# A change to a kernel

A Trainium2 kernel in Tile for eight cores. Each change is traced through the code before it is run; then its result is given, and at the end why.

## The reference

~~~python
import jax, jax.numpy as jnp
from jax import lax
import numpy as np
D_MODEL = 2048
BATCH = 1
SEQ = 256
DEPTH = 1
CHUNK = 64
N_LEFT_CHUNKS = 8
BAND = (N_LEFT_CHUNKS + 1) * CHUNK
ATT_WIDTH = D_MODEL // 2
ATT_HEADS = 8
ATT_HEAD_DIM = ATT_WIDTH // ATT_HEADS
MAX_REL = 128
REL_SIZE = 2 * MAX_REL + 1
GRN_WIDTH = D_MODEL - ATT_WIDTH
GRN_HEADS = 8
GRN_KEY_DIM = GRN_WIDTH // GRN_HEADS
GRN_VAL_DIM = GRN_WIDTH // GRN_HEADS
MIX_WIDTH = ATT_WIDTH + GRN_WIDTH
IN_COLS = 3 * ATT_WIDTH + 4 * GRN_WIDTH
D_FF = -(-8 * D_MODEL // (3 * 256)) * 256
EPS = 1e-6
kernel_name = "hybrid_chunk_attn_hgrn2_block"
def rmsnorm(x, gain):
    xf = x.astype(jnp.float32)
    y = xf * lax.rsqrt(jnp.mean(xf * xf, axis=-1, keepdims=True) + EPS)
    return (y * gain.astype(jnp.float32)).astype(x.dtype)
def chunk_band_attention(q, k, v, rel_bias):
    B, S, H, Dh = q.shape
    n_chunks = S // CHUNK
    qc = q.reshape(B, n_chunks, CHUNK, H, Dh)
    pad = ((0, 0), (N_LEFT_CHUNKS * CHUNK, 0), (0, 0), (0, 0))
    kp = jnp.pad(k, pad).reshape(B, n_chunks + N_LEFT_CHUNKS, CHUNK, H, Dh)
    vp = jnp.pad(v, pad).reshape(B, n_chunks + N_LEFT_CHUNKS, CHUNK, H, Dh)
    band_idx = jnp.arange(n_chunks)[:, None] + jnp.arange(N_LEFT_CHUNKS + 1)[None, :]
    kb = kp[:, band_idx].reshape(B, n_chunks, BAND, H, Dh)
    vb = vp[:, band_idx].reshape(B, n_chunks, BAND, H, Dh)
    scores = jnp.einsum('bcqhd,bckhd->bhcqk', qc, kb,
                        preferred_element_type=jnp.float32) * (Dh ** -0.5)
    dist = N_LEFT_CHUNKS * CHUNK + jnp.arange(CHUNK)[:, None] - jnp.arange(BAND)[None, :]
    rel_idx = jnp.clip(dist, -MAX_REL, MAX_REL) + MAX_REL
    bias = rel_bias.astype(jnp.float32)[:, rel_idx]
    scores = scores + bias[None, :, None]
    key_chunk = (jnp.arange(n_chunks)[:, None] - N_LEFT_CHUNKS
                 + jnp.arange(BAND)[None, :] // CHUNK)
    valid = key_chunk >= 0
    scores = jnp.where(valid[None, None, :, None, :], scores, jnp.finfo(jnp.float32).min)
    p = jax.nn.softmax(scores, axis=-1).astype(v.dtype)
    out = jnp.einsum('bhcqk,bckhd->bcqhd', p, vb)
    return out.reshape(B, S, H, Dh)
def hgrn2_mixer(q_raw, f_raw, i_val, g_raw, lb, gnorm_gain):
    B, S, _ = q_raw.shape
    n_chunks = S // CHUNK
    dtype = q_raw.dtype
    q = jax.nn.silu(q_raw.astype(jnp.float32))
    lbf = lb.astype(jnp.float32)
    f = lbf + (1.0 - lbf) * jax.nn.sigmoid(f_raw.astype(jnp.float32))
    k = 1.0 - f
    shp_k = (B, n_chunks, CHUNK, GRN_HEADS, GRN_KEY_DIM)
    q = q.reshape(shp_k)
    k = k.reshape(shp_k)
    b = jnp.cumsum(jnp.log(f).reshape(shp_k), axis=2)
    b_last = b[:, :, -1:]
    v = i_val.astype(jnp.float32).reshape(B, n_chunks, CHUNK, GRN_HEADS, GRN_VAL_DIM)
    q_dec = q * jnp.exp(b)
    a = jnp.einsum('bcthk,bcshk->bchts', q_dec, k * jnp.exp(-b))
    causal = jnp.tril(jnp.ones((CHUNK, CHUNK), dtype=bool))
    a = jnp.where(causal, a, 0.0)
    o_intra = jnp.einsum('bchts,bcshv->bcthv', a, v)
    u = jnp.einsum('bcshk,bcshv->bchkv', k * jnp.exp(b_last - b), v)
    decay = jnp.exp(b_last[:, :, 0])
    def step(state, inp):
        u_c, d_c = inp
        return d_c[..., None] * state + u_c, state
    s0 = jnp.zeros((B, GRN_HEADS, GRN_KEY_DIM, GRN_VAL_DIM), jnp.float32)
    _, s_start = lax.scan(step, s0, (jnp.swapaxes(u, 0, 1), jnp.swapaxes(decay, 0, 1)))
    s_start = jnp.swapaxes(s_start, 0, 1)
    o_inter = jnp.einsum('bcthk,bchkv->bcthv', q_dec, s_start)
    o = (o_intra + o_inter).reshape(B, S, GRN_HEADS, GRN_VAL_DIM)
    o = o * lax.rsqrt(jnp.mean(o * o, axis=-1, keepdims=True) + EPS) * gnorm_gain.astype(jnp.float32)
    o = o.reshape(B, S, GRN_HEADS * GRN_VAL_DIM) * jax.nn.silu(g_raw.astype(jnp.float32))
    return o.astype(dtype)
def setup_float32(seed: int = 0) -> dict:
    key = jax.random.key(0)
    ks = jax.random.split(key, 16)
    f32 = jnp.float32
    x = jax.random.normal(ks[0], (BATCH, SEQ, D_MODEL), f32)
    norm1_gain = 1.0 + 0.02 * jax.random.normal(ks[1], (DEPTH, D_MODEL), f32)
    w_in = jax.random.normal(ks[2], (DEPTH, D_MODEL, IN_COLS), f32) * D_MODEL ** -0.5
    rel_bias = 0.1 * jax.random.normal(ks[3], (DEPTH, ATT_HEADS, REL_SIZE), f32)
    lower_bounds = 0.1 * jax.random.normal(ks[4], (DEPTH + 1, GRN_WIDTH), f32)
    grn_norm_gain = 1.0 + 0.02 * jax.random.normal(ks[5], (DEPTH, GRN_VAL_DIM), f32)
    attn_out_gain = 1.0 + 0.02 * jax.random.normal(ks[6], (DEPTH, ATT_WIDTH), f32)
    w_out = jax.random.normal(ks[7], (DEPTH, MIX_WIDTH, D_MODEL), f32) * MIX_WIDTH ** -0.5
    norm2_gain = 1.0 + 0.02 * jax.random.normal(ks[8], (DEPTH, D_MODEL), f32)
    w_gate = jax.random.normal(ks[9], (DEPTH, D_MODEL, D_FF), f32) * D_MODEL ** -0.5
    w_up = jax.random.normal(ks[10], (DEPTH, D_MODEL, D_FF), f32) * D_MODEL ** -0.5
    w_down = jax.random.normal(ks[11], (DEPTH, D_FF, D_MODEL), f32) * D_FF ** -0.5
    final_gain = 1.0 + 0.02 * jax.random.normal(ks[12], (D_MODEL,), f32)
    return {"x": x, "norm1_gain": norm1_gain, "w_in": w_in, "rel_bias": rel_bias,
            "lower_bounds": lower_bounds, "grn_norm_gain": grn_norm_gain,
            "attn_out_gain": attn_out_gain, "w_out": w_out, "norm2_gain": norm2_gain,
            "w_gate": w_gate, "w_up": w_up, "w_down": w_down, "final_gain": final_gain}
def reference_float32(x, norm1_gain, w_in, rel_bias, lower_bounds, grn_norm_gain, attn_out_gain,
              w_out, norm2_gain, w_gate, w_up, w_down, final_gain):
    B, S, _ = x.shape
    lb_all = jnp.cumsum(jax.nn.softmax(lower_bounds.astype(jnp.float32), axis=0), axis=0)
    for l in range(DEPTH):
        h = rmsnorm(x, norm1_gain[l])
        proj = h @ w_in[l]
        o1 = ATT_WIDTH
        q_a = proj[..., 0:o1].reshape(B, S, ATT_HEADS, ATT_HEAD_DIM)
        k_a = proj[..., o1:2 * o1].reshape(B, S, ATT_HEADS, ATT_HEAD_DIM)
        v_a = proj[..., 2 * o1:3 * o1].reshape(B, S, ATT_HEADS, ATT_HEAD_DIM)
        base = 3 * ATT_WIDTH
        q_r = proj[..., base:base + GRN_WIDTH]
        f_r = proj[..., base + GRN_WIDTH:base + 2 * GRN_WIDTH]
        i_r = proj[..., base + 2 * GRN_WIDTH:base + 3 * GRN_WIDTH]
        g_r = proj[..., base + 3 * GRN_WIDTH:base + 4 * GRN_WIDTH]
        attn = chunk_band_attention(q_a, k_a, v_a, rel_bias[l]).reshape(B, S, ATT_WIDTH)
        attn = rmsnorm(attn, attn_out_gain[l])
        rec = hgrn2_mixer(q_r, f_r, i_r, g_r, lb_all[l], grn_norm_gain[l])
        mixed = jnp.concatenate([attn, rec.astype(attn.dtype)], axis=-1)
        x = x + (mixed @ w_out[l]).astype(x.dtype)
        h2 = rmsnorm(x, norm2_gain[l])
        ff = jax.nn.silu(h2 @ w_gate[l]) * (h2 @ w_up[l])
        x = x + (ff @ w_down[l]).astype(x.dtype)
    return rmsnorm(x, final_gain)
_drawn_inputs = setup_float32
def setup_float32(seed=0):
    import zlib
    import numpy as np
    out = dict(_drawn_inputs(seed))
    spreads = {}
    factors = {'lower_bounds': 8.0,
     'grn_norm_gain': 6.814,
     'attn_out_gain': 4.566,
     'norm2_gain': 4.718,
     'final_gain': 2.903}
    for name, (base, spread) in spreads.items():
        noise = np.random.default_rng([zlib.crc32(name.encode()), seed]).standard_normal(out[name].shape)
        drawn = base * np.exp(spread * noise) if base else spread * noise
        out[name] = __import__('jax').numpy.asarray(drawn.astype(out[name].dtype))
    for name, factor in factors.items():
        out[name] = (out[name] * factor).astype(out[name].dtype)
    return out
def setup_inputs():
    return {k: jnp.asarray(v).astype(jnp.bfloat16) for k, v in setup_float32(0).items()}
def reference(**inputs):
    out = reference_float32(**{k: v.astype(jnp.float32) for k, v in inputs.items()})
    return jax.tree.map(lambda v: v.astype(jnp.bfloat16), out)
~~~

## The kernel

This version passes the check below. Parts that the changes do not touch are left out, as marked.

~~~python
import concourse.bass as bass
from concourse import mybir
BF = mybir.dt.bfloat16
F32 = mybir.dt.float32
U8 = mybir.dt.uint8
ACT = mybir.ActivationFunctionType
ALU = mybir.AluOpType
AXX = mybir.AxisListType.X
EPS = 1e-6
G8 = [list(range(8))]
A8 = ("core_a", "core_b", "hbm")
SCALE = 128 ** -0.5
# ... lines 13 to 25 left out
def kernel(tc, ins, outs):
    nc = tc.nc
    with tc.sbuf_pool(name="sb", bufs=1) as sb:
        with tc.manual_schedule():
            _body(tc, nc, ins, outs, sb)
def _body(tc, nc, ins, outs, sb):
    with tc.psum_pool(name="ps", bufs=1) as pp:
        _stages(tc, nc, ins, outs, sb, pp)
def _stages(tc, nc, ins, outs, sb, pp):
# ... lines 35 to 40 left out
    def T(name, shape, dt=BF, tag=None):
        return sb.tile(shape, dt, name=name, **({"tag": tag} if tag else {}))
    V, A, P, PE, SP = nc.vector, nc.scalar, nc.gpsimd, nc.tensor, nc.sync
    wm = T("wm", [128, 512])
    V.memset(wm[:].bitcast(F32), 0.0)
    def warm(n, wj=None):
        wb = bank(j=wj)
        for _ in range(n):
            PE.matmul(wb[:], lhsT=wm[:, 0:128], rhs=wm[:], start=True, stop=True)
    warm(5)
    inflight = []
    def load(out, in_, depth=4, after=(), eng=SP):
        i_ = eng.dma_start(out=out, in_=in_).ins
        deps = [d for d in after]
        if depth and len(inflight) >= depth:
            deps.append(inflight[-depth])
        for d in deps:
            tc.add_manual_dep(i_, d.name, SYNC, reason="load pacing")
        inflight.append(i_)
        return i_
    x = ins["x"][0]
    xs = T("xs", [128, 2, 2048])
    xsf = xs[:].rearrange("p h c -> p (h c)")
    xv = x.rearrange("(h p) c -> p h c", p=128)
    for c in range(4):
        load(xs[:, :, c * 512:(c + 1) * 512], xv[:, :, c * 512:(c + 1) * 512], depth=0)
    pid = SP.partition_id()
    par = pid % 2
    pr = pid // 2
    wv = ins["w_in"][0].rearrange("(k p) c -> p k c", p=128)
# ... lines 71 to 75 left out
    col = [SP.snap(tbase[r] + qoff[r]) for r in range(3)]
    gcol = SP.snap(pid * 128 + 6144)
    owncol = SP.snap(pid * 256)
    def load_win(r, k0, k1, **kw):
        load(win[r][:, k0:k1, :], wv[:, k0:k1, bass.ds(col[r], 256)], **kw)
    A.preload_act_table_set("natural_log_exp_and_others")
    g1r = T("g1r", [16, 128])
    A.dma_start(out=g1r[:], in_=ins["norm1_gain"][0].rearrange("(k p) -> k p", p=128))
    apid = A.partition_id()
    acol = A.snap((4096 - (apid % 2) * 1024) + ((apid // 2 + 3) % 4) * 256)
    for c in range(4):
        load(win[0][:, 4 * c:4 * c + 4, :], wv[:, 4 * c:4 * c + 4, bass.ds(acol, 256)], depth=0, eng=A)
    identf = T("identf", [128, 128], F32)
    P.memset(identf[:], 0.0)
    P.affine_select(out=identf[:], in_=identf[:], compare_op=ALU.not_equal, fill=1.0, base=0,
                    pattern=[[-1, 128]], channel_multiplier=1)
    ident = T("ident", [128, 128])
    V.tensor_copy(ident[:], identf[:])
    rext = nc.dram_tensor("rext", [512], BF)
    rb = ins["rel_bias"][0]
    P.dma_start(out=rext[0:257].rearrange("(o c) -> o c", o=1), in_=rb[0:1, 0:257])
    P.dma_start(out=rext[257:512].rearrange("(c o) -> c o", o=1), in_=rb[0:1, 256:257].broadcast_to([255, 1]))
    lbr = T("lbr", [128, 2])
    P.dma_start(out=lbr[:], in_=ins["lower_bounds"].rearrange("r p -> p r"))
    gn = T("gn", [128, 1])
    P.dma_start(out=gn[:], in_=ins["grn_norm_gain"].rearrange("o p -> p o"))
    ag = T("ag", [128, 1])
    P.dma_start(out=ag[:], in_=ins["attn_out_gain"].rearrange("o p -> p o"))
    g2 = T("g2", [128, 2])
    P.dma_start(out=g2[:], in_=ins["norm2_gain"][0].rearrange("(b p) -> p b", p=128))
    fg = T("fg", [128, 256])
    P.dma_start(out=fg[:], in_=ins["final_gain"][:].rearrange("(o c) -> o c", o=1).broadcast_to([128, 256]))
    anti = T("anti", [128, 128])
    P.memset(anti[:], 0.0)
    P.affine_select(out=anti[:], in_=anti[:], compare_op=ALU.not_equal, fill=1.0, base=-127,
                    pattern=[[1, 128]], channel_multiplier=1)
    cmf = T("cmf", [128, 128], F32)
    P.memset(cmf[:], 1.0)
    P.affine_select(out=cmf[:], in_=cmf[:], compare_op=ALU.is_ge, fill=0.0, base=0,
                    pattern=[[1, 128]], channel_multiplier=-1)
    ones = T("ones", [128, 128])
    V.memset(ones[:], 1.0)
    ones8 = T("ones8", [8, 128], F32)
    V.memset(ones8[:], 1.0)
    epsb = T("epsb", [128, 1], F32)
    V.memset(epsb[:], EPS)
    g1p = bank(BF)
    PE.transpose(g1p[:, 0:16], g1r[:], ident[0:16, 0:16])
    g1 = T("g1", [128, 16], F32)
    V.tensor_copy(g1[:], g1p[:, 0:16])
    sndb = T("sndb", [128, 3, 8, 256])
    rcvb = T("rcvb", [128, 3072], F32)
    snd = [sndb[:, 0], sndb[:, 0], sndb[:, 1]]
    rcv2 = [rcvb[:, 1024 * r:1024 * r + 1024].bitcast(BF).rearrange("p (s t) -> p s t", s=8) for r in range(2)]
    rcv = [rcv2[0], rcv2[0], rcv2[1]]
    for r in (0, 2):
        P.memset(snd[r].rearrange("p s t -> p (s t)").bitcast(F32), 0.0)
    hk = T("hk", [128, 2, 128])
    for b in range(2):
        src = rext[1 + 128 * b:1 + 128 * b + 128]
        P.dma_start(out=hk[:, b, :], in_=bass.AP(tensor=src.tensor, offset=src.offset, ap=[[1, 128], [1, 128]]))
    def rsqrt_mean(out, in_, n, tmp):
        p = out.shape[0]
        A.activation(tmp, in_, ACT.Ln, bias=epsb[0:p, :], scale=1.0 / n)
        A.activation(out, tmp, ACT.Exp, scale=-0.5)
    vpid = V.partition_id()
    vpr = vpid // 2
    vq = [V.snap(((vpr + 3 - r) % 4) * 2) for r in range(3)]
    ppid = P.partition_id()
    pp1 = P.snap(((ppid // 2 + 2) % 4) * 2)
    vp = [V.snap(((vpr + r + 1) % 4) * 2) for r in range(3)]
    xt = T("xt", [128, 16, 256])
    xo = T("xo", [128, 2, 2, 128], F32)
    junk = xo[:, 0].rearrange("p b t -> p (b t)").bitcast(BF)
    loc = [None] + [T(f"loc{r}", [128, 2, 256]) for r in (1, 2)]
    mx = [T(f"mx{h}", [128, 2, 128]) for h in range(2)]
    mall = [T(f"mall{h}", [128, 8, 2, 128]) for h in range(2)]
    sa = [T(f"sa{h}", [1, 128], F32) for h in range(2)]
    saall = [T(f"saall{h}", [8, 128], F32) for h in range(2)]
    x2g = [T(f"x2g{h}", [128, 2, 128]) for h in range(2)]
    h2b = T("h2b", [128, 2, 8, 2, 128])
    h2 = [h2b[:, h] for h in range(2)]
    sx = [T(f"sx{h}", [1, 128], F32) for h in range(2)]
    sxall = [T(f"sxall{h}", [8, 128], F32) for h in range(2)]
    sndf = sndb[:].rearrange("p r s t -> p (r s t)")
# ... lines 161 to 170 stand in the diff
    wgu = T("wgu", [128, 16, 2, 704])
    gv = ins["w_gate"][0].rearrange("(k p) c -> p k c", p=128)
    uv = ins["w_up"][0].rearrange("(k p) c -> p k c", p=128)
    wl = xsf[:, 0:2048].rearrange("p (k c) -> p k c", k=16)
    wd = winb[:].rearrange("p r k c -> p (r k c)").rearrange("p (r b c) -> p r b c", r=8, b=6)
    dv = ins["w_down"][0].rearrange("(r q) c -> r q c", q=704)
    def load_gu(c0, c1, **kw):
# ... lines 178 to 185 stand in the diff
            kw = {"rearrange": pattern} if a2a else {"repeat": pattern}
            inc = cc.remote_dma_broadcast_einops(dst, src, remote_sem=s, **kw)
            return (s, inc, dst)
        def recv(tok):
            cc.wait_inc(tok[0], tok[1], acquire=[tok[2]])
        ss1 = T("ss1", [128, 2, 4], F32)
        pj = [None] * 3
        def proj(r, k0, k1):
            if k0 == 0:
                pj[r] = bank()
            for k in range(k0, k1):
                for b in range(2):
                    PE.matmul(pj[r][:, b * 256:(b + 1) * 256], lhsT=win[r][:, k, b * 128:(b + 1) * 128],
                              rhs=xt[:, k, :], start=(k == 0 and b == 0), stop=(k == 15), skip_group_check=True)
        for c in range(4):
            pt = bank(BF)
            ptv = pt[:].rearrange("p (k h t) -> p k h t", k=4, h=2)
            for k in range(4):
# ... lines 204 to 221 stand in the diff
        rs1 = T("rs1", [128, 2], F32)
        s1t = T("s1t", [128, 2], F32)
        rsqrt_mean(rs1[:], s1[:], 2048, s1t[:])
        mq = T("mq", [1, 128])
        V.memset(mq[:], 0.0)
        V.memset(mq[:, 0:64], 1.0)
        mk = T("mk", [1, 128])
        V.memset(mk[:], 0.0)
        V.memset(mk[:, 64:128], -1e30)
        cm = T("cm", [128, 256], U8)
        for h in range(2):
            V.tensor_copy(cm[:, 128 * h:128 * h + 128], cmf[:])
            V.memset(cm[0:64, 128 * h + 64:128 * h + 128], 0)
        cmask = T("cmask", [128, 256], F32)
        V.memset(cmask[:], 1.0)
        for c in range(4):
            V.memset(cmask[:, 64 * c:64 * c + 1], 0.0)
        at = T("at", [128, 2, 128])
        V.memset(at[:], 0.0)
        lbe = T("lbe", [128, 4], F32)
        V.tensor_tensor(lbe[:, 0:1], lbr[:, 1:2], lbr[:, 0:1], op=ALU.subtract)
        A.activation(lbe[:, 0:1], lbe[:, 0:1], ACT.Exp)
        V.tensor_scalar(lbe[:, 0:1], lbe[:, 0:1], 1.0, None, op0=ALU.add)
        V.reciprocal(lbe[:, 1:2], lbe[:, 0:1])
        V.tensor_scalar(lbe[:, 2:3], lbe[:, 1:2], -1.0, 1.0, op0=ALU.mult, op1=ALU.add)
        gnf = T("gnf", [128, 1], F32)
        V.tensor_copy(gnf[:], gn[:])
        agf = T("agf", [128, 1], F32)
        V.tensor_copy(agf[:], ag[:])
        g2f = T("g2f", [128, 2], F32)
        V.tensor_copy(g2f[:], g2[:])
        proj(1, 0, 8)
        proj(1, 8, 16)
        rbp = bank()
        for h in range(2):
            PE.matmul(rbp[:, h * 128:(h + 1) * 128], lhsT=rs1[:, h:h + 1].broadcast_to([128, 128]),
                      rhs=identf[:], start=True, stop=True)
        rbc = T("rbc", [128, 256], F32)
        A.copy(rbc[:], rbp[:, 0:256])
        rbq = T("rbq", [128, 256], F32)
        P.tensor_scalar(rbq[:], rbc[:], SCALE, None, op0=ALU.mult)
        e1 = evac(1)
# ... lines 264 to 272 stand in the diff
        recv(a0)
        fq, qr = [sndf[:, 4096 + 1024 * i:5120 + 1024 * i].bitcast(F32).rearrange("p (s t) -> p s t", s=2) for i in range(2)]
        rb2 = rbc[:].unsqueeze(1).broadcast_to([128, 2, 256])
        V.tensor_tensor(qr, rcv[0][:, bass.ds(vp[0], 2), :], rb2, op=ALU.mult)
        V.tensor_scalar(fq, qr, -40.0, None, op0=ALU.max)
# ... lines 278 to 283 stand in the diff
        A.activation(fs, fs, ACT.Ln, bias=1.0)
        A.activation(fs, fs, ACT.Exp, scale=-1.0)
        V.tensor_scalar(ft, fs, lbe[:, 2:3], lbe[:, 1:2], op0=ALU.mult, op1=ALU.add)
        A.activation(qs, fq[:, 1, :], ACT.Exp, scale=-1.0)
        A.activation(lf, ft, ACT.Ln)
        A.activation(qs, qs, ACT.Ln, bias=1.0)
        A.activation(qs, qs, ACT.Exp, scale=-1.0)
# ... lines 291 to 297 stand in the diff
        turn[1] = 6
        for h in range(2):
            sc = bank()
            for kb in range(h + 1):
                o = sc[:, kb * 128:(kb + 1) * 128]
                PE.matmul(o, lhsT=qa[:, h * 128:(h + 1) * 128], rhs=ka[:, kb * 128:(kb + 1) * 128],
                          start=True, stop=False)
                PE.matmul(o, lhsT=hk[:, h - kb, :], rhs=anti[:], start=False, stop=(kb != h))
                if kb == h:
                    PE.matmul(o, lhsT=mq[:], rhs=mk[:], start=False, stop=True)
            nm = T(f"nm{h}", [128, 1], F32)
            V.tensor_reduce(nm[:], sc[:, 0:128 * (h + 1)], axis=AXX, op=ALU.max, negate=True)
            scs.append(sc)
            nms.append(nm)
        gp = bank()
        for k in range(16):
            PE.matmul(gp[:, 0:256], lhsT=wg_own[:, k, :], rhs=xt[:, k, :], start=(k == 0), stop=(k == 15))
        pxo = bank(BF, 0)
        for h in range(2):
            for b in range(2):
                PE.transpose(pxo[:, (2 * h + b) * 128:(2 * h + b + 1) * 128],
                             xown_s[:, h, b * 128:(b + 1) * 128], ident[:])
        pe_, rsum, rinv, pbs, pts = [], [], [], [], []
        for h in range(2):
            nk = 128 * (h + 1)
            pe_.append(T(f"pe{h}", [128, nk], F32))
            rsum.append(T(f"rsum{h}", [128, 1], F32))
            rinv.append(T(f"rinv{h}", [128, 1], F32))
            pbs.append(T(f"pb{h}", [128, nk]))
            pts.append(T(f"pt{h}", [128, nk]))
        def softexp(h):
            A.activation(pe_[h][:], scs[h][:, 0:128 * (h + 1)], ACT.Exp, bias=nms[h][:], accum_out=rsum[h][:])
        def softnorm(h):
            V.reciprocal(rinv[h][:], rsum[h][:])
            V.tensor_scalar(pbs[h][:], pe_[h][:], rinv[h][:], None, op0=ALU.mult)
        def soft_t(h):
            ptp = bank(BF)
            for kb in range(h + 1):
                PE.transpose(ptp[:, kb * 128:(kb + 1) * 128], pbs[h][:, kb * 128:(kb + 1) * 128], ident[:])
            A.copy(pts[h][:], ptp[:, 0:128 * (h + 1)])
        bt = T("bt", [128, 256], F32)
        V.tensor_tensor_scan(bt[:], cmask[:], lf, 0.0, op0=ALU.mult, op1=ALU.add)
        gr = T("gr", [128, 256], F32)
        gc = T("gc", [128, 256], F32)
        gsg = T("gsg", [128, 256], F32)
        sg = T("sg", [128, 256], F32)
        softexp(0)
        softnorm(0)
        eb = T("eb", [128, 256], F32)
        A.activation(enb, bt[:], ACT.Exp, scale=-1.0)
        A.activation(eb[:], bt[:], ACT.Exp)
        kd = T("kd", [128, 256])
        V.tensor_tensor(kd[:], kt, enb, op=ALU.mult)
        V.tensor_tensor(gr[:], gp[:, 0:256], rbc[:], op=ALU.mult)
        P.tensor_scalar(gc[:], gr[:], -40.0, None, op0=ALU.max)
        kl = T("kl", [128, 256])
        ebl = eb[:].rearrange("p (c t) -> p c t", c=4)[:, :, 63:64]
        V.tensor_tensor(kl[:].rearrange("p (c t) -> p c t", c=4), kd[:].rearrange("p (c t) -> p c t", c=4),
                        ebl.broadcast_to([128, 4, 64]), op=ALU.mult)
        qd = T("qd", [128, 256])
        V.tensor_tensor(qd[:], qf, eb[:], op=ALU.mult)
        softexp(1)
        recv(a2)
        vtp = bank(BF)
        for i in range(2):
            for h in range(2):
                PE.transpose(vtp[:, (2 * i + h) * 128:(2 * i + h + 1) * 128],
                             rcv[2][:, bass.ds(pp2 + i, 1), h * 128:(h + 1) * 128].rearrange("p o t -> p (o t)"), ident[:])
        vt = T("vt", [128, 2, 2, 128])
        vtv = vtp[:, 0:512].rearrange("p (a b c) -> p a b c", a=2, b=2)
        for h in range(2):
            A.activation(vt[:, :, h, :], vtv[:, :, h, :], ACT.Copy, scale=rs1[:, h:h + 1])
        vi, va = vt[:, 0], vt[:, 1]
        soft_t(0)
        klp = bank(BF)
        for h in range(2):
            PE.transpose(klp[:, h * 128:(h + 1) * 128], kl[:, h * 128:(h + 1) * 128], ident[:])
        klt = T("klt", [128, 2, 128])
        V.tensor_copy(klt[:].rearrange("p h k -> p (h k)"), klp[:, 0:256])
        aps = bank()
        for h in range(2):
            PE.matmul(aps[:, h * 128:(h + 1) * 128], lhsT=kd[:, h * 128:(h + 1) * 128], rhs=qd[:, h * 128:(h + 1) * 128],
                      start=True, stop=True)
        V.copy_predicated(at[:].rearrange("p h t -> p (h t)"), cm[:], aps[:, 0:256])
        up = [bank() for _ in range(2)]
        ub = lambda c: up[c % 2][:, (c // 2) * 128:(c // 2) * 128 + 128]
        for c in range(3):
            lo = 64 * (c % 2)
            PE.matmul(ub(c), lhsT=klt[lo:lo + 64, c // 2, :], rhs=vi[lo:lo + 64, c // 2, :],
                      start=True, stop=True)
        stb = [T(f"stb{c}", [128, 128]) for c in range(3)]
        stf0 = T("stf0", [128, 128], F32)
        stf1 = T("stf1", [128, 128], F32)
        sts = [None] + stb
        sqa = [T(f"sqa{h}", [128, 128]) for h in range(2)]
        sqo = [T(f"sqo{h}", [128, 128]) for h in range(2)]
        osg = [T(f"osg{h}", [128, 128], F32) for h in range(2)]
        rso = [T(f"rso{h}", [128, 128], F32) for h in range(2)]
        rst = [T(f"rst{h}", [128, 128], F32) for h in range(2)]
        V.tensor_copy(stb[0][:], ub(0))
        A.activation(gsg[:], gc[:], ACT.Exp, scale=-1.0)
        A.activation(gsg[:], gsg[:], ACT.Ln, bias=1.0)
        A.activation(gsg[:], gsg[:], ACT.Exp, scale=-1.0)
        for h in range(2):
            hs = slice(128 * h, 128 * h + 128)
            P.tensor_tensor(sg[:, hs], gr[:, hs], gsg[:, hs], op=ALU.mult)
        softnorm(1)
        V.tensor_copy(stf0[:], ub(0))
        V.scalar_tensor_tensor(stf1[:], in0=stf0[:], scalar=eb[:, 127:128], in1=ub(1), op0=ALU.mult, op1=ALU.add)
        oa, og = [], []
        def out_rec(h):
            o = bank()
            PE.matmul(o[:, 0:128], lhsT=vi[:, h, :], rhs=at[:, h, :], start=True, stop=False)
            if h == 0:
                PE.matmul(o[:, 64:128], lhsT=sts[1][:], rhs=qd[:, 64:128], start=False, stop=True)
            else:
# ... lines 414 to 419 stand in the diff
            return sso
        def out_att(h):
            o = bank()
            for kb in range(h + 1):
                PE.matmul(o[:, 0:128], lhsT=va[:, kb, :], rhs=pts[h][:, kb * 128:(kb + 1) * 128],
                          start=(kb == 0), stop=(kb == h))
            oa.append(o)
            A.activation(sqa[h][:], o[:, 0:128], ACT.Square)
            V.tensor_scalar(mx[h][:, 0, :], o[:, 0:128], agf[:], None, op0=ALU.mult)
        def att_sq(h):
            o = bank()
            PE.matmul(o[0:1, 0:128], lhsT=ones[:, 0:1], rhs=sqa[h][:], start=True, stop=True)
            V.tensor_copy(sa[h][:], o[0:1, 0:128])
        a_sa, a_mx = [], []
        def finish_mix(h, sso):
            rsqrt_mean(rso[h][:], sso[:, 0:128], 128, rst[h][:])
            V.tensor_tensor(osg[h][:], og[h][:, 0:128], sg[:, h * 128:(h + 1) * 128], op=ALU.mult)
            att_sq(h)
            a_sa.append(send(saall[h][:], sa[h][:], "R p f -> S (R p) f"))
            m = V.scalar_tensor_tensor(mx[h][:, 1, :], in0=osg[h][:], scalar=gnf[:], in1=rso[h][:],
                                       op0=ALU.mult, op1=ALU.mult)
            a_mx.append(send(mall[h][:].rearrange("p r a t -> p r (a t)"), mx[h][:].rearrange("p a t -> p (a t)")))
            return m
        out_att(0)
        sso0 = out_rec(0)
# ... lines 445 to 453 stand in the diff
        gu = [(c, s_) for c in range(8) for s_ in (0, 1)]
        def load_gu2(n, **kw):
            for _ in range(n):
                c, s_ = gu.pop(0)
# ... lines 458 to 465 stand in the diff
            ssx = bank(j=j)
            for b in range(2):
                PE.matmul(ssx[0:1, 0:128], lhsT=ones[:, 0:1], rhs=sqx[h][:, b, :], start=(b == 0), stop=(b == 1))
            V.tensor_copy(sx[h][:], ssx[0:1, 0:128])
            a_sx.append(send(sxall[h][:], sx[h][:], "R p f -> S (R p) f"))
        for h in range(2):
            jb = 5 * h
            recv(a_sa[h])
            rp = bank(j=jb)
            PE.matmul(rp[:, 0:128], lhsT=ones8[:], rhs=saall[h][:], start=True, stop=True)
            ra = T(f"ra{h}", [128, 128], F32)
            rat = T(f"rat{h}", [128, 128], F32)
            rag = T(f"rag{h}", [128, 2, 128], F32, tag="rag")
            rsqrt_mean(ra[:], rp[:, 0:128], 1024, rat[:])
            for b in range(2):
                A.activation(rag[:, b, :], ra[:], ACT.Copy, scale=g2f[:, b:b + 1])
            recv(a_mx[h])
            yv = [bank(j=jb + 1 + s_)[:, 0:256].rearrange("p (b t) -> p b t", b=2) for s_ in range(2)]
            for s_ in (1, 0):
                for b in range(2):
                    for r in range(8):
                        PE.matmul(yv[s_][:, b, :], lhsT=wo[:, 8 * s_ + r, b * 128:(b + 1) * 128],
                                  rhs=mall[h][:, r, s_, :], start=(r == 0), stop=(r == 7))
                if s_ == 1:
                    if h == 1:
                        sum_x2(0, 3)
                    rr = T(f"rr{h}", [128, 2, 128], F32, tag="rr")
                    V.tensor_tensor(rr[:], yv[1], xo[:, h], op=ALU.add)
                    rrg = T(f"rrg{h}", [128, 2, 128], F32, tag="rrg")
                    V.tensor_tensor(rrg[:], rr[:], g2f[:].unsqueeze(2).broadcast_to([128, 2, 128]), op=ALU.mult)
            tag_ = T(f"tag{h}", [128, 2, 128], F32, tag="tag")
            V.tensor_tensor(tag_[:], yv[0], rag[:], op=ALU.mult)
            xg = V.tensor_tensor(x2g[h][:], tag_[:], rrg[:], op=ALU.add)
            a_h2.append(send(h2[h].rearrange("p r a t -> p r (a t)"), x2g[h][:].rearrange("p a t -> p (a t)")))
            ta = T(f"ta{h}", [128, 2, 128], F32, tag="ta")
# ... lines 501 to 516 stand in the diff
        r2s = [T(f"r2{h}", [128, 128], F32) for h in range(2)]
        r2t = T("r2t", [128, 128], F32)
        def rstd2(h):
            recv(a_sx[h])
# ... lines 521 to 611 stand in the diff
            rf = T(f"rf{h}", [128, 1], F32)
# ... lines 613 to 617 stand in the diff
~~~

## The check

Each version is built for the chip and then run in the instruction-level simulator with its race detector on. The run must end, and the outputs must be finite and agree with the reference within bounds. A version can fail by a data race, a semaphore race, a deadlock, NaN or inf, wrong values, a read of memory that it has not written, or a refusal by the build. The simulator fills memory that was never written with NaN and refuses most reads of bytes that still belong to an earlier tile. Tile gives a tile its slot at its first write; tiles of one tag take their slots in the order in which the code first writes them, while other ready work may be reordered; a deadlock over slots is found when the kernel is built.

## Change 1, to the kernel above

~~~diff
--- before.py
+++ after.py
@@ -161,10 +161,11 @@
     ff = [sndf[:, 768 * h:768 * h + 768].rearrange("p (n t) -> p n t", n=6) for h in range(2)]
     gsb, slb, usb = [sndf[:, 1536 * i:1536 * i + 1536].bitcast(F32).rearrange("p (n t) -> p n t", n=6)
                      for i in (1, 2, 3)]
-    fall = [T(f"fall{h}", [128, 8, 5, 128]) for h in range(2)]
+    falla = [T(f"falla{h}", [128, 8, 3, 128]) for h in range(2)]
+    fallb = [T(f"fallb{h}", [128, 8, 2, 128]) for h in range(2)]
     fall5 = [mall[0][0:64, 4 * h:4 * h + 4].rearrange("p r s t -> p (r s t)").rearrange("p (r t) -> p r t", r=8)
              for h in range(2)]
-    fin = [T(f"fin{h}", [128, 129], F32) for h in range(2)]
+    fin = [T(f"fin{h}", [128, 258]) for h in range(2)]
     finall = [rcvb[:, 1032 * h:1032 * h + 1032].rearrange("p (r c) -> p r c", r=8) for h in range(2)]
     wo = T("wo", [128, 16, 256])
     wov = ins["w_out"][0].rearrange("(k p) c -> p k c", p=128)
@@ -178,8 +179,8 @@
         for c in range(c0, c1):
             load(wgu[:, 2 * c:2 * c + 2, 0, :], gv[:, 2 * c:2 * c + 2, :], **kw)
             load(wgu[:, 2 * c:2 * c + 2, 1, :], uv[:, 2 * c:2 * c + 2, :])
-    shared = [t[:] for t in [rcvb] + mall + saall + [h2b] + sxall + fall]
-    with tc.collective(replica_groups=G8, shared_outs=shared, sems=17) as cc:
+    shared = [t[:] for t in [rcvb] + mall + saall + [h2b] + sxall + falla + fallb]
+    with tc.collective(replica_groups=G8, shared_outs=shared, sems=18) as cc:
         sems = list(cc.sems)
         def send(dst, src, pattern="R p f -> S p R f", a2a=False):
             s = sems.pop(0)
@@ -204,18 +205,22 @@
                 for h in range(2):
                     cc_ = (4 * c + k) * 128
                     PE.transpose(ptv[:, k, h, :], xs[:, h, cc_:cc_ + 128], ident[:])
-            V.tensor_tensor(xt[:, 4 * c:4 * c + 3, :], pt[:, 0:768].rearrange("p (k t) -> p k t", k=3),
-                            g1[:, 4 * c:4 * c + 3].unsqueeze(2).broadcast_to([128, 3, 256]), op=ALU.mult)
-            A.activation(xt[:, 4 * c + 3, :], pt[:, 768:1024], ACT.Copy, scale=g1[:, 4 * c + 3:4 * c + 4])
+            V.tensor_tensor(xt[:, 4 * c:4 * c + 2, :], pt[:, 0:512].rearrange("p (k t) -> p k t", k=2),
+                            g1[:, 4 * c:4 * c + 2].unsqueeze(2).broadcast_to([128, 2, 256]), op=ALU.mult)
+            for k in (2, 3):
+                A.activation(xt[:, 4 * c + k, :], pt[:, 256 * k:256 * k + 256], ACT.Copy,
+                             scale=g1[:, 4 * c + k:4 * c + k + 1])
+        for c in range(4):
             for h in range(2):
                 A.activation(junk, xs[:, h, c * 512:(c + 1) * 512], ACT.Square, accum_out=ss1[:, h, c:c + 1])
         proj(0, 0, 16)
         def evac(r):
             src = pj[r][:].rearrange("p (b t) -> p b t", b=2)
             return V.tensor_copy(snd[r][:, bass.ds(vq[r], 2), :], src)
-        for r in (1, 2):
-            for c in range(4):
-                load_win(r, 4 * c, 4 * c + 4)
+        for c in range(4):
+            load_win(1, 4 * c, 4 * c + 4)
+        for c in range(2):
+            load_win(2, 4 * c, 4 * c + 4)
         evac(0)
         s1 = T("s1", [128, 2], F32)
         V.tensor_reduce(s1[:], ss1[:], axis=AXX, op=ALU.add)
@@ -264,9 +269,10 @@
         a0 = send(rcv[0], snd[0], "R p S f -> S p R f", a2a=True)
         load_wg = lambda c, **kw: load(wg_own[:, 4 * c:4 * c + 4, :], wv[:, 4 * c:4 * c + 4, bass.ds(gcol, 128)], **kw)
         xown_s = T("xown_s", [128, 2, 256])
-        for c in range(4):
-            load_wg(c, after=[e1.ins] if c == 0 else [])
-        load(xown_s[:], xv[:, :, bass.ds(owncol, 256)])
+        for c in range(2, 4):
+            load_win(2, 4 * c, 4 * c + 4, after=[e1.ins] if c == 2 else [])
+        for c in range(2):
+            load_wg(c)
         proj(2, 0, 16)
         f32t = lambda i: xsf[:, 512 * i:512 * i + 512].bitcast(F32)
         fs, ft, kt, lf, qs, enb, qf = [f32t(i) for i in range(7)]
@@ -278,6 +284,9 @@
         e2 = evac(2)
         for i, b_ in enumerate((rbq, rbc)):
             P.tensor_tensor(loc[1][:, i, :], rcv[1][:, bass.ds(pp1 + i, 1), :].rearrange("p o t -> p (o t)"), b_[:], op=ALU.mult)
+        for c in range(2, 4):
+            load_wg(c, after=[e2.ins] if c == 2 else [])
+        load(xown_s[:], xv[:, :, bass.ds(owncol, 256)])
         a2 = send(rcv[2], snd[2], "R p S f -> S p R f", a2a=True)
         qa, ka = loc[1][:, 0, :], loc[1][:, 1, :]
         A.activation(fs, fq[:, 0, :], ACT.Exp, scale=-1.0)
@@ -291,7 +300,7 @@
         P.tensor_scalar(kt, ft, -1.0, 1.0, op0=ALU.mult, op1=ALU.add)
         P.tensor_tensor(qf, qr[:, 1, :], qs, op=ALU.mult)
         for c in (2, 3, 0, 1):
-            load(wo[:, 4 * c:4 * c + 4, :], wov[:, 4 * c:4 * c + 4, :], after=[e2.ins] if c == 2 else [])
+            load(wo[:, 4 * c:4 * c + 4, :], wov[:, 4 * c:4 * c + 4, :])
         load_gu(0, 1)
         pp2 = PE.snap(((PE.partition_id() // 2 + 3) % 4) * 2)
         scs, nms = [], []
@@ -414,6 +423,8 @@
                 PE.matmul(o[:, 0:64], lhsT=sts[2][:], rhs=qd[:, 128:192], start=False, stop=False)
                 PE.matmul(o[:, 64:128], lhsT=sts[3][:], rhs=qd[:, 192:256], start=False, stop=True)
             og.append(o)
+            if h == 0:
+                warm(2, wj=1)
             A.activation(sqo[h][:], o[:, 0:128], ACT.Square)
             sso = bank()
             PE.matmul(sso[:, 0:128], lhsT=ones[:], rhs=sqo[h][:], start=True, stop=True)
@@ -445,9 +456,9 @@
         m0 = finish_mix(0, sso0)
         V.scalar_tensor_tensor(stb[2][:], in0=stf1[:], scalar=eb[:, 191:192], in1=ub(2), op0=ALU.mult, op1=ALU.add)
         V.tensor_copy(stb[1][:], stf1[:])
+        warm(4, wj=1)
         soft_t(1)
         A.copy(xo[:].rearrange("p a b t -> p (a b t)"), pxo[:, 0:512])
-        warm(3, wj=1)
         sso1 = out_rec(1)
         out_att(1)
         m1 = finish_mix(1, sso1)
@@ -458,8 +469,8 @@
                 load(wgu[:, 2 * c:2 * c + 2, s_, :], (gv, uv)[s_][:, 2 * c:2 * c + 2, :], **kw)
                 kw.pop("after", None)
         gu.pop(0), gu.pop(0)
-        load_gu2(2, after=[m0.ins])
-        load_gu2(2, after=[m1.ins])
+        load_gu2(1, after=[m0.ins])
+        load_gu2(1, after=[m1.ins])
         x2b, a_h2, a_sx, rrs = [], [], [], []
         sqx = [T(f"sqx{h}", [128, 2, 128]) for h in range(2)]
         def sum_x2(h, j):
@@ -501,16 +512,13 @@
             V.tensor_tensor(ta[:], yv[0], ra[:].unsqueeze(1).broadcast_to([128, 2, 128]), op=ALU.mult)
             x2 = T(f"x2{h}", [128, 2, 128])
             V.tensor_tensor(x2[:], ta[:], rr[:], op=ALU.add)
-            load_gu2(1 if h == 0 else 9, after=[xg.ins])
+            load_gu2(1 if h == 0 else len(gu), after=[xg.ins])
             A.activation(sqx[h][:], x2[:], ACT.Square)
             x2b.append(x2)
             if h == 0:
                 warm(5, wj=3)
             else:
                 warm(2, wj=4)
-        for c in range(8):
-            V.tensor_copy(wl[:, 2 * c:2 * c + 2, :].rearrange("p k (s f) -> p k s f", s=2),
-                          wgu[:, 2 * c:2 * c + 2, :, 640:704])
         for r in range(8):
             load(wd[:, r, 0:5, :], dv[r, 0:640, :].rearrange("(b p) c -> p b c", p=128))
         load(wd[0:64, :, 5, :], dv[:, 640:704, :].rearrange("r p c -> p r c"))
@@ -521,91 +529,106 @@
             rp = bank()
             PE.matmul(rp[:, 0:128], lhsT=ones8[:], rhs=sxall[h][:], start=True, stop=True)
             rsqrt_mean(r2s[h][:], rp[:, 0:128], 2048, r2t[:])
-        def glu(h, gp_, up_, np_, f0, n):
-            rb_ = r2s[h][0:np_, :].unsqueeze(1).broadcast_to([np_, n, 128])
-            gs, sl, us = [t_[0:np_, f0:f0 + n, :] for t_ in (gsb, slb, usb)]
-            V.tensor_tensor(gs, gp_.rearrange("p (n t) -> p n t", n=n), rb_, op=ALU.mult)
+        def glu_parts(h, j):
+            c, n0, n1 = 128 * h, 0, 128
+            if j == 5:
+                gp_, up_, n1 = bk[5][0:64, c:c + 128], bk[5][64:128, c:c + 128], 64
+            else:
+                gp_, up_ = bk[j][:, c:c + 128], bk[j][:, 256 + c:384 + c]
+            return (gp_, up_, r2s[h][0:n1, :]) + tuple(t_[0:n1, j, :] for t_ in (gsb, slb, usb))
+        def glu_in(h, j):
+            gp_, up_, rb_, gs, sl, us = glu_parts(h, j)
+            V.tensor_tensor(gs, gp_, rb_, op=ALU.mult)
             A.activation(sl, gs, ACT.Silu)
-            V.tensor_tensor(us, up_.rearrange("p (n t) -> p n t", n=n), rb_, op=ALU.mult)
-            V.tensor_tensor(ff[h][0:np_, f0:f0 + n, :], us, sl, op=ALU.mult)
+            V.tensor_tensor(us, up_, rb_, op=ALU.mult)
+        def glu_out(h, j):
+            gp_, up_, rb_, gs, sl, us = glu_parts(h, j)
+            V.tensor_tensor(ff[h][0:64 if j == 5 else 128, j, :], us, sl, op=ALU.mult)
+            if j == 2:
+                a_fa.append(send(falla[h][:].rearrange("p r a t -> p r (a t)"), ff[h][:, 0:3, :].rearrange("p a t -> p (a t)")))
+            if j == 4:
+                a_fb.append(send(fallb[h][:].rearrange("p r a t -> p r (a t)"), ff[h][:, 3:5, :].rearrange("p a t -> p (a t)")))
+            if j == 5:
+                a_f5.append(send(fall5[h], ff[h][0:64, 5, :]))
         def wcol(i, k):
             if i == 10:
                 return wl[:, k, :]
             return wgu[:, k, i % 2, 128 * (i // 2):128 * (i // 2) + 128]
-        a_ff, a_f5 = [], []
-        def send_ff(h):
-            a_ff.append(send(fall[h][:].rearrange("p r a t -> p r (a t)"), ff[h][:, 0:5, :].rearrange("p a t -> p (a t)")))
-        def send_f5(h):
-            a_f5.append(send(fall5[h], ff[h][0:64, 5, :]))
+        a_fa, a_fb, a_f5 = [], [], []
         turn[1] = 2
         bk = [bank(j=j) for j in range(5)]
-        order = (10, 8, 9, 0, 1, 2, 3, 4, 5, 6, 7)
-        KB = 6
         def up_mm(i, k, h):
             c = (i % 2) * 256 + 128 * h
             PE.matmul(bk[i // 2][:, c:c + 128], lhsT=wcol(i, k), rhs=h2b[:, h, k // 2, k % 2, :],
                       start=(k == 0 and i % 2 == 0 and h == 0), stop=(k == 15), skip_group_check=True)
-        for h in range(2):
-            recv(a_h2[h])
-            for k in range(KB):
-                for i in range(10):
-                    up_mm(i, k, h)
-                if h == 0 and k == 1:
-                    sum_x2(1, 5)
+        KB, KE = 8, 14
+        for k0 in range(0, KB, 4):
+            for h in range(2):
+                if k0 == 0:
+                    recv(a_h2[h])
+                for k in range(k0, k0 + 4):
+                    for i in range(10):
+                        up_mm(i, k, h)
+                    if h == 0 and k == 1:
+                        sum_x2(1, 5)
         bk.append(bank(j=5))
+        for c in range(8):
+            V.tensor_copy(wl[:, 2 * c:2 * c + 2, :].rearrange("p k (s f) -> p k s f", s=2),
+                          wgu[:, 2 * c:2 * c + 2, :, 640:704])
         for h in range(2):
             rstd2(h)
         A.preload_act_table_set("silu_and_others")
-        for k in range(KB, 16):
-            if k == 12:
-                for kk in range(KB):
-                    for h in range(2):
-                        up_mm(10, kk, h)
-            for i in order:
-                if i == 10 and k < 12:
-                    continue
+        for k in range(KB, KE):
+            for i in range(10):
                 up_mm(i, k, 0)
-            if k == 12:
-                for kk in range(KB, 12):
-                    up_mm(10, kk, 0)
-        def blk(i, h, p0=0, p1=128):
-            c = (i % 2) * 256 + 128 * h
-            return bk[i // 2][p0:p1, c:c + 128]
-        def glu_blk(h, j):
-            if j == 5:
-                glu(h, blk(10, h, 0, 64), blk(10, h, 64, 128), 64, 5, 1)
-                send_f5(h)
-            else:
-                glu(h, blk(2 * j, h), blk(2 * j + 1, h), 128, j, 1)
-        for j in (5, 4, 0, 1, 2, 3):
-            glu_blk(0, j)
-        send_ff(0)
-        for j in (5, 4, 0, 1, 2, 3):
+        for j in range(6):
             for i in ((10,) if j == 5 else (2 * j, 2 * j + 1)):
-                for k in range(KB, 16):
+                for k in range(0 if j == 5 else KE, 16):
+                    up_mm(i, k, 0)
+            glu_in(0, j)
+            if j > 0:
+                glu_out(0, j - 1)
+        glu_out(0, 5)
+        for j in range(6):
+            for i in ((10,) if j == 5 else (2 * j, 2 * j + 1)):
+                for k in range(0 if j == 5 else KB, 16):
                     up_mm(i, k, 1)
-            glu_blk(1, j)
+            glu_in(1, j)
+            glu_out(1, j)
         A.preload_act_table_set("natural_log_exp_and_others")
-        send_ff(1)
         for h in range(2):
             yd = bank()
             o = yd[:, 0:256]
             for b in range(2):
                 PE.matmul(yd[:, b * 128:(b + 1) * 128], lhsT=x2b[h][:, b, :], rhs=ident[:], start=(b == 0), stop=False,
                           skip_group_check=True)
+            def down(r, b):
+                if b == 5:
+                    l, w_ = fall5[h][:, r, :], wd[0:64, r, 5, :]
+                else:
+                    l, w_ = (falla[h][:, r, b, :] if b < 3 else fallb[h][:, r, b - 3, :]), wd[:, r, b, :]
+                PE.matmul(o, lhsT=l, rhs=w_, start=False, stop=(r == 7 and b == 5), skip_group_check=True)
+            recv(a_fa[h])
+            if h == 0:
+                recv(a_fb[h])
+                for r in range(8):
+                    for b in range(5):
+                        down(r, b)
+            else:
+                for r in range(8):
+                    for b in range(3):
+                        down(r, b)
+                recv(a_fb[h])
+                for r in range(8):
+                    for b in range(3, 5):
+                        down(r, b)
             recv(a_f5[h])
             for r in range(8):
-                PE.matmul(o, lhsT=fall5[h][:, r, :], rhs=wd[0:64, r, 5, :], start=False, stop=False,
-                          skip_group_check=True)
-            recv(a_ff[h])
-            for r in range(8):
-                for b in range(5):
-                    PE.matmul(o, lhsT=fall[h][:, r, b, :], rhs=wd[:, r, b, :], start=False, stop=(r == 7 and b == 4),
-                              skip_group_check=True)
+                down(r, 5)
             jk = T(f"jk{h}", [128, 256], F32, tag="jk")
-            A.activation(jk[:], o, ACT.Square, accum_out=fin[h][:, 128:129])
-            V.tensor_tensor(fin[h][:, 0:128].bitcast(BF), o, fg[:], op=ALU.mult)
-            a_fin = send(finall[h], fin[h][:])
+            A.activation(jk[:], o, ACT.Square, accum_out=fin[h][:, 256:258].bitcast(F32))
+            V.tensor_tensor(fin[h][:, 0:256], o, fg[:], op=ALU.mult)
+            a_fin = send(finall[h], fin[h][:].bitcast(F32))
             recv(a_fin)
             sf = T(f"sf{h}", [128, 1], F32)
             V.tensor_reduce(sf[:], finall[h][:, :, 128:129].rearrange("p r o -> p (r o)"), axis=AXX, op=ALU.add)
@@ -613,5 +636,7 @@
             rft = T(f"rft{h}", [128, 1], F32)
             rsqrt_mean(rf[:], sf[:], 2048, rft[:])
             yo_ = xs[:, h, :].rearrange("p (r c) -> p r c", r=8)
-            V.tensor_scalar(yo_, finall[h][:, :, 0:128].bitcast(BF), rf[:], None, op0=ALU.mult)
-            SP.dma_start(out=outs[0][0, h * 128:(h + 1) * 128, :], in_=xs[:, h, :])
+            V.tensor_scalar(yo_[:, 0:5, :], finall[h][:, 0:5, 0:128].bitcast(BF), rf[:], None, op0=ALU.mult)
+            A.activation(yo_[:, 5:8, :], finall[h][:, 5:8, 0:128].bitcast(BF), ACT.Copy, scale=rf[:])
+            SP.dma_start(out=outs[0][0, h * 128:(h + 1) * 128, 0:1280], in_=xs[:, h, 0:1280])
+            A.dma_start(out=outs[0][0, h * 128:(h + 1) * 128, 1280:2048], in_=xs[:, h, 1280:2048])
~~~

### Trace

1. Hunks in order.
- Tiles: `fall` splits into `falla` [128,8,3,128] and `fallb` [128,8,2,128]; `fin` becomes bf16 [128,258].
- Collective: `shared` lists the new tiles and `sems` goes from 17 to 18.
- `xt` evacuation: V takes two k blocks and A takes two; the Square loop moves after all four `c`.
- Loads: half of `win[2]`, `wg_own` and `xown_s` are issued later; `wo` loses its `after`.
- Warm-ups: `warm(2, wj=1)` in `out_rec(0)`, and `warm(4, wj=1)` before `soft_t(1)` in place of `warm(3)`.
- `load_gu2` counts are 1, 1, 1, `len(gu)`; the `wl` copies move after the first up-projection part.
- Up-projection: KB=8, KE=14, `glu_in`/`glu_out`, three sends per half.
- Down projection: order is fa, fb, f5; `fin` views change.
- Output: V writes five column blocks, A writes three, and each has its own DMA.

2. Tile sizes. `falla` is 8·3·128·2 = 6144 bytes and `fallb` is 4096, together the 10240 of `fall`. `fin` is 258·2 = 516 bytes, equal to 129·4. There is no growth.

3. Do the semaphores suffice? Each `send` runs `sems.pop(0)`. Before: a0, a2, and two each of sa, mx, sx, h2, ff, f5, fin, which is 2+14 = 16 of 17. After: ff is replaced by fa and fb, so 2+16 = 18 of 18. The list comes from `cc.sems`, created with `sems=18`; the old code simply had one spare. The printed lines do not show whether `cc.sems` exposes every one of them, which leaves a small doubt. Each token still has its own semaphore, so no two sends share one.

4. `xt`. For c=0, V writes k 0,1 from `pt[:,0:512]`, and A writes k=2 from 512:768 and k=3 from 768:1024. For c=3 the scale index reaches 15 of the 16 in `g1`. All 16 blocks are written before `proj(0,0,16)`. V and A read one PSUM bank; could they collide? The Trainium skill's PSUM page says any two engines on one bank and quadrant collide, so an order is needed. Tile serialises same-bank pairs of two engines within a tensor, and the tensor here is `pt`.

5. Squares. `junk` holds 512 bf16 in `xo[:,0]` (256 F32). All eight `ss1` columns are written before `V.tensor_reduce(s1...)`. `xo` is rewritten later by `A.copy(xo...)`, a tracked dependency on the same engine. Closed.

6. Could the delayed loads deadlock SP? `load_win(2,8,12, after=[e1.ins])` waits for `evac(1)`, which needs `proj(1)`, hence `win[1]`, loaded earlier on SP. `proj(2)` needs `win[2]` blocks 2 and 3, which come before anything waiting on e2. `load_wg(2, after=[e2.ins])` waits for `evac(2)`; e2 follows `proj(2)` and V's work on a0, and a0 needs `snd[0]` from evac 0 and 1. No edge points forward. `gp` reads `wg_own` and `pxo` reads `xown_s`, both after their loads in the code. Where `wg_own` lives is left out; its writes and reads stay tracked under that name. `wo` is its own tile, so losing its `after` removes only pacing.

7. Warm banks. With `turn[1] = 6`, bank 0 is pinned to `pxo`, and the old code already warmed on bank 1 in this phase. Earlier owners (`pj`) have their last reads, `evac`, before this point. The body of `bank` is left out. The rotating calls keep their sequence, since only `wj=1` calls move; nothing reads a warm tile. Closed.

8. Weight loads. `gu` has 16 entries; two are popped, then 1, 1, 1, leaving 11 for `len(gu)`. Total 14, as before. All `wgu` blocks are loaded.

9. `wl` lies on `xsf[:,0:2048]`. Is it read before its copies? `up_mm(10,...)` occurs only at j==5, after the copies; the first two passes use `range(10)`. The copies overwrite fs, ft, kt and lf, whose readers are finished stages. V waits there for `wgu` loads, whose `after` is `xg`, earlier on V. `sum_x2(1,5)`, with V's copy of `sx[1]`, stands at k0=0, h=0, k=1, before the copies. `k == 1` is met once, so `a_sx` has two entries.

10. Coverage of k. For h=0, i<10: 0..7 (two groups of four), 8..13, then 14 and 15 in the j loop. For h=1: 0..7, then 8..15. For i=10: 0..15 for each h. No k is missed or doubled.

11. Accumulate flags. `start` fires at k=0, even i, h=0 and clears the bank's bits. Next, i odd at k=0 finds clear bits and overwrites its columns 256:384; h=1 at k=0 overwrites 128:256 and 384:512. The Trainium skill's PSUM page gives this as a working idiom for groups on disjoint columns. For bank 5 the only start is i=10, h=0, k=0; sixteen matmuls later h=1 writes columns 128:256 with clear bits. Between them nothing else starts a group in bank 5, because `ssx` there was copied to `sx[1]` before `bk[5]` was first written. `rp` in `rstd2` uses the rotating banks after `turn[1] = 2`; the same call stood there with six banks pinned before.

12. GLU. For j=4, h=1: gate `bk[4][:,128:256]`, up `bk[4][:,384:512]`, matching `c = (i % 2) * 256 + 128 * h`. j=5 takes partitions 0:64 and 64:128, matching the gate-then-up layout of `wl`; its two V inputs there are one PSUM and one SBUF, so the SBUF quadrant hazard does not arise. `gsb`, `slb` and `usb` have a slot per j, reused by h=1; h=0's readers are tracked. In h=0 `glu_out(0, j-1)` follows `glu_in(0, j)`, and `glu_out(0,5)` closes the series. V reading half 0 of a bank while PE resumes half 1 is the same-bank case, serialised.

13. Sends. At j==2, `ff[h]` 0..2 are written; at j==4, 3..4; at j==5, block 5. Shapes 384 and 256 match `falla` and `fallb`. Could a remote `fall5` write hit a core still reading `mall[0]`? A sender computes `ff` only after receiving every core's `h2[0]`, each produced from `yv` sums that read all of `mall[0]`. Ordered. `falla` and `fallb` have no earlier use.

14. Down. `down` indexes `fallb` with b-3 in 0..1. For each h, 40+8 products run, and the last is `down(7,5)`, the only one with stop. Every `recv` precedes the reads of its tile, and all sends of both halves precede the first of these waits, so no core waits on an unsent block.

15. `fin`. A writes 256:258 as one F32 at byte 512, aligned; V writes 0:256 in bf16. The send views 129 F32, matching `finall`. Both parts are written before it.

16. Output. V covers 5·256 = 1280 columns and A covers 768, summing to 2048. A's Copy takes a per-partition `rf`, legal as with `rs1`; `recv(a_fin)` acquires the whole `finall[h]`, so A's read is ordered as V's is. `rf` written then read on A is a tracked dependency. The DMAs write disjoint columns. `xs[:,0,:]` over `wl` is written after the last `up_mm(10,15,1)` feeding it.

17. Forecast. No fault is found. The riskiest new access is the late group in bank 5 relying on one start for both halves; it closes on `start=(k == 0 and i % 2 == 0 and h == 0)` with h=0 run first. Residual doubt rests on the exactly used semaphore list and the unseen `bank` body. The version is expected to pass.

Verdict before the run: it passes the check (chance of passing: 87 in 100).

### Result

The version passed the check.

## Why change 1 passed

A near version produced NaN or inf:

~~~text
concourse.bass_interp.WorkerFailure: Worker process crashed during simulation: 2 (exit code 1), 5 (exit code 1)
Worker 2 raised bass_rust.NonfiniteError: fin0_199 has 1 nan elements, 0.0030281007751937986%
(The other workers' errors are in this exception's `raised`, and on stderr.)
~~~

From that version to this one:

~~~diff
--- before.py
+++ after.py
@@ -167,5 +167,5 @@
              for h in range(2)]
     fin = [T(f"fin{h}", [128, 258]) for h in range(2)]
-    finall = [rcvb[:, 1032 * h:1032 * h + 1032].bitcast(BF).rearrange("p (r c) -> p r c", r=8) for h in range(2)]
+    finall = [rcvb[:, 1032 * h:1032 * h + 1032].rearrange("p (r c) -> p r c", r=8) for h in range(2)]
     wo = T("wo", [128, 16, 256])
     wov = ins["w_out"][0].rearrange("(k p) c -> p k c", p=128)
@@ -629,14 +629,14 @@
             A.activation(jk[:], o, ACT.Square, accum_out=fin[h][:, 256:258].bitcast(F32))
             V.tensor_tensor(fin[h][:, 0:256], o, fg[:], op=ALU.mult)
-            a_fin = send(finall[h], fin[h][:])
+            a_fin = send(finall[h], fin[h][:].bitcast(F32))
             recv(a_fin)
             sf = T(f"sf{h}", [128, 1], F32)
-            V.tensor_reduce(sf[:], finall[h][:, :, 256:258].bitcast(F32).rearrange("p r o -> p (r o)"), axis=AXX, op=ALU.add)
+            V.tensor_reduce(sf[:], finall[h][:, :, 128:129].rearrange("p r o -> p (r o)"), axis=AXX, op=ALU.add)
             rf = T(f"rf{h}", [128, 1], F32)
             rft = T(f"rft{h}", [128, 1], F32)
             rsqrt_mean(rf[:], sf[:], 2048, rft[:])
             yo_ = xs[:, h, :].rearrange("p (r c) -> p r c", r=8)
-            V.tensor_scalar(yo_[:, 0:5, :], finall[h][:, 0:5, 0:256], rf[:], None, op0=ALU.mult)
-            A.activation(yo_[:, 5:8, :], finall[h][:, 5:8, 0:256], ACT.Copy, scale=rf[:])
+            V.tensor_scalar(yo_[:, 0:5, :], finall[h][:, 0:5, 0:128].bitcast(BF), rf[:], None, op0=ALU.mult)
+            A.activation(yo_[:, 5:8, :], finall[h][:, 5:8, 0:128].bitcast(BF), ACT.Copy, scale=rf[:])
             SP.dma_start(out=outs[0][0, h * 128:(h + 1) * 128, 0:1280], in_=xs[:, h, 0:1280])
             A.dma_start(out=outs[0][0, h * 128:(h + 1) * 128, 1280:2048], in_=xs[:, h, 1280:2048])
~~~

The easiest place to break was the new type of `fin`. `T(f"fin{h}", [128, 258])` is now bf16, but its last two elements hold one F32: `accum_out=fin[h][:, 256:258].bitcast(F32)`. Its low 16 bits are mantissa bits and, read as bf16, can form a NaN.

The near version sent `fin[h][:]` as bf16. The message reports one NaN in `fin0_199`, 0.0030281%, which is 1 of 128·258 = 33024 bf16 elements. The message gives no element index, but the lines that compute these values are the same in the version that passed with finite outputs, so no result and no F32 sum was NaN: the element can only be the low half of a sum. Worker 5's own error is not printed.

`send(finall[h], fin[h][:].bitcast(F32))`, with `finall` back as an F32 view, keeps it right. The sum is read as the F32 it is. A word made of two packed bf16 results takes its exponent from its upper half, so finite results cannot make a NaN. The receiver reads `finall[h][:, :, 128:129]` as F32 and casts only `0:128` back with `.bitcast(BF)`.

The deciding rule, that a value is tested for NaN in the type of the view used, comes from the message and the differing lines.

On a chip. No chip run of this version is shown, and a pass in the simulator leaves that open.

The trace in hindsight. Step 15 set down the deciding line, "The send views 129 F32", but only as a shape and alignment match; it never asked what the F32 bits are in a bf16 view, so the real risk was missed.

Step 9, "`wgu` loads, whose `after` is `xg`": false as a whole. `load_gu(0, 1)` has no `after`, two batches use `m0` and `m1`, and `kw.pop("after", None)` leaves it on the first load of a batch only.

Step 11, "sixteen matmuls later": 16 for h=0 in bank 5, then 5·2·8 = 80 in other banks, so 96.

Step 7 rested on the left-out `bank`. The pass settles the semaphore list of step 3, 18 of 18, and that bank doubt in the simulator.

To carry over. When a tile's type changes and an F32 sum is packed inside a bf16 tile, check the type of every view that sends or reads those bytes, since half of an F32 read as bf16 can be a NaN.
